# A change to a kernel

A Trainium2 kernel in raw Bass. Each change is traced through the code before it is run; then its result is given, and at the end why.

## The inputs

From the reference program:

~~~python
D_MODEL = 1024
BATCH = 1
SEQ = 1024
DEPTH = 1
DEC_BATCH = 8
DEC_SEQ = 4
PAST_LEN = 8192
PAGE_SIZE = 128
POOL_WIDTH = D_MODEL // 2
POOL_WINDOWS = (2, 4, 8, 16)
N_POOL_GROUPS = len(POOL_WINDOWS)
POOL_GROUP = POOL_WIDTH // N_POOL_GROUPS
POOL_PAD = max(POOL_WINDOWS) - 1
N_HEADS = 8
N_KV_HEADS = 2
HEAD_DIM = 64
GQA_GROUP = N_HEADS // N_KV_HEADS
ATTN_WIDTH = N_HEADS * HEAD_DIM
WINDOW = 128
ATTN_BLOCK = 128
D_FF = 4 * D_MODEL
RMS_EPS = 1e-6
NEG_INF = -1e30
IN_SIZES = (POOL_WIDTH, ATTN_WIDTH, N_KV_HEADS * HEAD_DIM, N_KV_HEADS * HEAD_DIM, D_MODEL, D_MODEL)
IN_SPLITS = tuple(int(s) for s in np.cumsum(IN_SIZES)[:-1])
IN_WIDTH = int(sum(IN_SIZES))
kernel_name = "hybrid_pool_swa_gated_decoder_step"
_drawn_inputs = setup_inputs
def setup_inputs(seed: int = 0) -> dict:
    key = jax.random.key(seed)
    ks = jax.random.split(key, 24)
    f32 = jnp.float32
    nrm = lambda k, shape, s: jax.random.normal(k, shape, f32) * s
    return {
        "x_prompt": nrm(ks[0], (BATCH, SEQ, D_MODEL), 1.0),
        "x_sample": nrm(ks[1], (DEC_BATCH, DEC_SEQ, D_MODEL), 1.0),
        "cache_k": nrm(ks[2], (DEPTH, DEC_BATCH, WINDOW, N_KV_HEADS, HEAD_DIM), 1.0),
        "cache_v": nrm(ks[3], (DEPTH, DEC_BATCH, WINDOW, N_KV_HEADS, HEAD_DIM), 1.0),
        "state_pool": nrm(ks[4], (DEPTH, DEC_BATCH, POOL_PAD, POOL_WIDTH), 1.0),
        "c_prompt": nrm(ks[5], (BATCH, D_MODEL), 1.0),
        "c_sample": nrm(ks[6], (DEC_BATCH, D_MODEL), 1.0),
        "w_ada": nrm(ks[7], (DEPTH, D_MODEL, 6 * D_MODEL), 0.5 * D_MODEL ** -0.5),
        "b_ada": nrm(ks[8], (DEPTH, 6 * D_MODEL), 0.01),
        "norm1_g": 1.0 + nrm(ks[9], (DEPTH, D_MODEL), 0.05),
        "w_in": nrm(ks[10], (DEPTH, D_MODEL, IN_WIDTH), D_MODEL ** -0.5),
        "w_pool": nrm(ks[11], (DEPTH, N_POOL_GROUPS, POOL_GROUP, POOL_GROUP), POOL_GROUP ** -0.5),
        "pool_scale": 1.0 + nrm(ks[12], (DEPTH, POOL_WIDTH), 0.1),
        "attn_sinks": nrm(ks[13], (DEPTH, N_HEADS), 1.0),
        "w_a": nrm(ks[14], (DEPTH, POOL_WIDTH, D_MODEL), POOL_WIDTH ** -0.5),
        "w_b": nrm(ks[15], (DEPTH, ATTN_WIDTH, D_MODEL), ATTN_WIDTH ** -0.5),
        "w_out": nrm(ks[16], (DEPTH, D_MODEL, D_MODEL), D_MODEL ** -0.5),
        "norm2_g": 1.0 + nrm(ks[17], (DEPTH, D_MODEL), 0.05),
        "w_up": nrm(ks[18], (DEPTH, D_MODEL, D_FF), D_MODEL ** -0.5),
        "w_down": nrm(ks[19], (DEPTH, D_FF, D_MODEL), D_FF ** -0.5),
        "final_g": 1.0 + nrm(ks[20], (D_MODEL,), 0.05),
    }
def setup_inputs(seed=0):
    import zlib
    import numpy as np
    out = dict(_drawn_inputs(seed))
    spreads = {}
    factors = {'b_ada': 3.522, 'pool_scale': 3.581, 'attn_sinks': 8.0, 'norm2_g': 2.732}
    for name, (base, spread) in spreads.items():
        noise = np.random.default_rng([zlib.crc32(name.encode()), seed]).standard_normal(out[name].shape)
        drawn = base * np.exp(spread * noise) if base else spread * noise
        out[name] = __import__('jax').numpy.asarray(drawn.astype(out[name].dtype))
    for name, factor in factors.items():
        out[name] = (out[name] * factor).astype(out[name].dtype)
    return out
~~~

## The kernel

This version passes the check below. Parts that the changes do not touch are left out, as marked.

~~~python
import concourse.bass as bass
from concourse import mybir
from contextlib import ExitStack
F32 = mybir.dt.float32
F32R = mybir.dt.float32r
ALU = mybir.AluOpType
ACT = mybir.ActivationFunctionType
AX = mybir.AxisListType
P = 128
D = 1024
DK = D // P
TP = 1024
NB, NT = 8, 4
TS = NB * NT
T = TP + TS
TW = (384, 384, 288)
TC = (0, 384, 768)
TM = max(TW)
BLK = TP // P
HD, NH, NKV = 64, 8, 2
G = NH // NKV
# ... lines 22 to 24 left out
NG = 4
PAD = 15
NMOD = 6 * DK
NC = 1 + NB
CW = 32
SK = NB * WIN + TS
EPS = 1e-6
SCALE = HD ** -0.5
Q0, U0, KZ, VZ = 0, 4, 8, 9
Z_ROW = (KZ, VZ, 0, 1, 2, 3, 4, 5, 6, 7)
N_Z, N_G, N_AB, N_O, N_F = 10, 16, 8, 8, 64
W_Z = 0
W_P = W_Z + N_Z
W_G = W_P + 1
W_AB = W_G + N_G
W_O = W_AB + N_AB
W_F = W_O + N_O
N_W = W_F + N_F
def unit_dmas(u):
# ... lines 44 to 49 stand in the diff
    if value > 0:
        eng.wait_ge(sem, value)
class Chain:
    def __init__(self, eng, sem):
        self.eng, self.sem, self.k = eng, sem, 0
    def step(self, ins):
        self.k += 1
        ins.then_inc(self.sem, 1)
        self.eng.wait_ge(self.sem, self.k)
class Banks:
    def __init__(self):
        self.n, self.of = [0] * 8, {}
    def take(self, bank, name):
        n = self.n[bank]
        self.n[bank] += 1
        self.of[name] = (bank, n)
        return n
def hybrid_decoder_step(nc, a, outs):
    y_p, y_s, nk_p, nv_p, npool_p, nk_s, nv_s, npool_s = outs
    ctx = ExitStack()
    with ctx:
        def sem(name):
            return ctx.enter_context(nc.semaphore(name))
# ... lines 73 to 75 left out
        def at(name, offset, shape, dt=F32):
            size = 4
            for s in shape[1:]:
                size *= s
            assert offset % 32 == 0 and offset + size <= arena_bytes, (name, offset, size)
            return nc.alloc_sbuf_tensor_at(name, shape, dt, offset=arena_at + offset)
        ROW = 4 * T
        RA, RB, RC, RD = 0, 8 * ROW, 16 * ROW, 32 * ROW
        RE = RC + 10 * ROW
# ... lines 85 to 98 left out
        mod = small("mod", [P, NMOD, NC])
        vec = small("vec", [P, 68])
        ident = small("ident", [P, P])
        ones = small("ones", [P, P])
        gain1 = small("gain1", [P, DK, NC])
        gain2 = small("gain2", [P, DK, NC])
        pool_s = small("pool_s", [P, NG, NB, PAD + NT])
# ... lines 106 to 136 left out
        h_hi = at("h_hi", RA, [P, DK, T], F32R)
        h_lo = at("h_lo", RB, [P, DK, T], F32R)
# ... lines 139 to 145 left out
        xT = at("xT", RC, [P, DK, T])
# ... lines 147 to 153 left out
        w0_hi = at("w0_hi", RC + 8 * ROW, [P, DK, P], F32R)
        w0_lo = at("w0_lo", RC + 8 * ROW + 4096, [P, DK, P], F32R)
        c_row = at("c_row", RE, [P, D])
# ... lines 157 to 165 stand in the diff
        vc = at("vc", RE + 4096, [P, NB, P])
        bias_s = at("bias_s", RE + 8192, [P, NKV, SK])
        vs_lo = at("vs_lo", RE, [P, NB, P], F32R)
        vs_hi = at("vs_hi", RE + 8192, [P, NB, P], F32R)
        kv_out = at("kv_out", RE + 20480, [P, 512])
        qs_hi = at("qs_hi", RE + 22528, [P, 4, TS], F32R)
        qs_lo = at("qs_lo", RE + 23040, [P, 4, TS], F32R)
        vn_hi = at("vn_hi", RE + 23552, [P, P], F32R)
        vn_lo = at("vn_lo", RE + 24064, [P, P], F32R)
        pr = at("pr", RE, [P, 2, G, 2 * P])
# ... lines 176 to 182 stand in the diff
        pst_hi = at("pst_hi", RD + 17408, [P, 9, P], F32R)
        pst_lo = at("pst_lo", RD + 22016, [P, 9, P], F32R)
        q_hi = at("q_hi", RD, [P, 4, P], F32R)
        q_lo = at("q_lo", RD + 2048, [P, 4, P], F32R)
# ... lines 187 to 205 left out
        psum = ctx.enter_context(nc.psum_tensor("psum", [P, 8, 512], F32))
        gates_d = nc.dram_tensor("gates_scratch", [8, P, 2, T], F32, kind="Internal").ap()
        xT_d = nc.dram_tensor("xT_scratch", [P, DK, T], F32, kind="Internal").ap()
        ready = [sem(f"ready{b}") for b in range(8)]
        free = [sem(f"free{b}") for b in range(8)]
        w_in = [sem("w_in0"), sem("w_in1")]
        w_hi_done, w_lo_done = sem("w_hi_done"), sem("w_lo_done")
        c_in, v_in, s_in, tab_in = sem("c_in"), sem("v_in"), sem("s_in"), sem("tab_in")
        const_done, c_sig, c_silu, pad_done = sem("const_done"), sem("c_sig"), sem("c_silu"), sem("pad_done")
# ... lines 215 to 223 stand in the diff
        kv_copied, ks_hi_done, ks_done, qs_done, vs_done = sem("kv_copied"), sem("ks_hi_done"), sem("ks_done"), sem("qs_done"), sem("vs_done")
        ss_nmax, ss_exp, ss_p, pst_hi_done = sem("ss_nmax"), sem("ss_exp"), sem("ss_p"), sem("pst_hi_done")
        qk_hi_done, qk_lo_done = sem("qk_hi_done"), sem("qk_lo_done")
        nmax_done, exp_done, p_done = sem("nmax_done"), sem("exp_done"), sem("p_done")
        g_saved = [sem("g_saved0"), sem("g_saved1")]
        d_hi_done, d_lo_done = sem("d_hi_done"), sem("d_lo_done")
        s_hi_done, s_lo_done = sem("s_hi_done"), sem("s_lo_done")
# ... lines 231 to 241 left out
        take, turn = banks.take, banks.of
# ... lines 243 to 245 left out
        def weights(u):
# ... lines 247 to 254 left out
            slot = u % 2 if u < W_P else (u - 1) % 2
# ... lines 256 to 264 left out
        def _(pe):
            mm = nc.tensor.matmul
# ... lines 267 to 270 left out
            def tile(name, bank, t, u, xhi, xlo, ks=range(DK)):
                whi, wlo = weights(u)
                wait(pe, free[bank], take(bank, name))
                for k in ks:
# ... lines 275 to 292 stand in the diff
                n = 3 if g < 2 else 2
                last = mm(psum[:, g, 0:n * P], ones[:, :], diag1[:, 3 * g:3 * g + n, :], start=True, stop=True)
                if g == 2:
                    last = mm(psum[:, g, n * P:TW[2]], ones[0:TS, :], diag1[0:TS, BLK, 0:TS], start=True, stop=True)
                last.then_inc(ready[g], 1)
            for b in range(BLK + 1):
                rows = P if b < BLK else TS
                pe.wait_ge(x_land[b], 16)
                for hf in range(2):
                    bank = 4 + 2 * (b % 2) + hf
                    wait(pe, free[bank], take(bank, ("x", b, hf)))
                    for q in range(4):
# ... lines 305 to 344 stand in the diff
                        last = mm3(psum[:, 3 * s + t, 0:TW[t]], weights(s)[0][:, k, :], weights(s)[1][:, k, :], h_hi[:, k, cols(t)], h_lo[:, k, cols(t)], k == 0, k == DK - 1)
# ... lines 346 to 353 stand in the diff
                    if hf == 0:
                        pe.wait_ge(kvc_in, 32)
                    for q in range(4):
                        last = nc.tensor.transpose(psum[:, 3 + hf, q * P:(q + 1) * P], kc[:, 4 * hf + q, :], ident[:, :])
                    last.then_inc(ready[3 + hf], 1)
                wait(pe, free[5], take(5, "kv"))
# ... lines 360 to 370 left out
            def sample_probs(kv):
                pe.wait_ge(ss_p, kv + 1)
                for q, bank in enumerate((4, 5, 3)):
# ... lines 374 to 377 left out
                    last.then_inc(ready[bank], 1)
            def sample_weigh(kv):
                for q in range(3):
                    copied(("st", kv, q))
                pe.wait_ge(vs_done, 1)
                wait(pe, free[6], take(6, ("so", kv)))
                for c in range(NB):
# ... lines 385 to 401 stand in the diff
                        sample_scores(0)
                    if i == 16:
# ... lines 404 to 429 left out
            def turn_probs(i, kv):
                pe.wait_ge(p_done, 2 * i + kv + 1)
                for kk in ([1] if i == 0 else [0, 1]):
                    bank = 3 + 2 * kv + kk
                    wait(pe, free[bank], take(bank, ("pt", i, kv, kk)))
                    for c in range(G):
                        last = nc.tensor.transpose(psum[:, bank, c * P:(c + 1) * P], pr[:, kv, c, kk * P:(kk + 1) * P], ident[:, :])
                    last.then_inc(ready[bank], 1)
# ... lines 438 to 448 left out
            def pool_map(g):
                pe.wait_ge(w_lo_done, W_P + 1)
                pe.wait_ge(d_lo_done, g + 1)
                for t in range(3):
                    wait(pe, free[t], take(t, ("pool", g, t)))
                    mm3(psum[:, t, 0:TW[t]], wp_hi[:, g, :], wp_lo[:, g, :], d_hi[:, cols(t)], d_lo[:, cols(t)], True, True).then_inc(ready[t], 1)
            for i in range(BLK):
                u = W_G + 2 * i
                turn_values(i)
                scores(i)
# ... lines 459 to 474 stand in the diff
                    for g in range(NG):
                        last = nc.tensor.transpose(psum[0:PAD, 3, g * P:(g + 1) * P], pool_last[:, g, :], ident[:, :])
                    last.then_inc(ready[3], 1)
                    wait(pe, free[4], take(4, "pool_tail"))
                    for g in range(NG):
                        last = nc.tensor.transpose(psum[0:NB * PAD, 4, g * P:(g + 1) * P], pool_tail[:, g, :], ident[:, :])
                    last.then_inc(ready[4], 1)
# ... lines 482 to 577 left out
                    tile(("last", t, j), j % 3, t, W_F + f, ff_hi, ff_lo)
# ... lines 579 to 584 left out
        def _(act):
            fn = nc.scalar.activation
            def there(name):
                bank, n = turn[name]
                act.wait_ge(ready[bank], n + 1)
                return free[bank]
# ... lines 591 to 593 left out
            def split_hi(u):
                act.wait_ge(w_in[u % 2], landed(u))
                if held_before(u) is not None:
                    there(last_of[held_before(u)])
                fn(weights(u)[0][:, 0:(NG if u == W_P else DK), :], w_raw[u % 2][:, 0:(NG if u == W_P else DK), :], ACT.Copy).then_inc(w_hi_done, 1)
            act.dma_start(c_row[0:1, :], a["c_prompt"]).then_inc(c_in, 16)
            act.dma_start(c_row[1:NC, :], a["c_sample"]).then_inc(c_in, 16)
            for r0, n, name in ((0, NMOD, "b_ada"), (NMOD, DK, "norm1_g"), (NMOD + DK, DK, "norm2_g"), (NMOD + 2 * DK, NG, "pool_scale")):
                act.dma_start(v_row[r0:r0 + n, :], a[name].rearrange("o (j p) -> (o j) p", p=P)).then_inc(v_in, 16)
            act.dma_start(s_row[0:NB * PAD, :], a["state_pool"][0].rearrange("b r c -> (b r) c")).then_inc(s_in, 16)
            act.dma_start(sink_p[:, :], a["attn_sinks"][0].partition_broadcast(P)).then_inc(tab_in, 16)
            for g in range(G):
                act.dma_start(sink_s[g * TS:(g + 1) * TS, :], a["attn_sinks"][0].rearrange("(v g) -> g v", g=G)[g].partition_broadcast(TS), allow_slow_non_contiguous=True).then_inc(tab_in, 16)
# ... lines 607 to 618 stand in the diff
                    done = there(("x", b, hf))
                    fn(xT[:, 4 * hf:4 * hf + 4, b * P:b * P + n], psum[:, 4 + 2 * (b % 2) + hf, :].rearrange("p (j c) -> p j c", c=P)[:, :, 0:n], ACT.Copy).then_inc(done, 1)
# ... lines 621 to 647 stand in the diff
                fn(z[:, Z_ROW[u], cols(t)], psum[:, turn["z", u, t][0], 0:TW[t]], ACT.Copy).then_inc(done, 1)
            for u in range(2):
# ... lines 650 to 656 stand in the diff
                fn(ps[:, kv, :], ps[:, kv, :], ACT.Exp, bias=nmx[:, kv, 0:1], accum_out=rsum[:, kv, 0:1])
# ... lines 658 to 671 stand in the diff
                        fn(ks_hi[:, 0:NB * WIN].rearrange("p (b k) -> p b k", b=2), psum[:, 3:5, :], ACT.Copy).then_inc(ks_hi_done, 1)
                        fn(ks_hi[:, NB * WIN:SK], z[:, KZ, TP:T], ACT.Copy).then_inc(ks_hi_done, 1)
                        done = there("kv")
                        fn(kv_out[:, 0:256], psum[:, 5, 0:256], ACT.Copy).then_inc(kv_copied, 1)
                        fn(kv_out[0:TS, 256:512], psum[0:TS, 5, 256:512], ACT.Copy).then_inc(done, 1)
# ... lines 677 to 693 left out
            def gate_copy(i, which, t):
                done = there(("g", W_G + 2 * i + which, t))
                wait(act, g_saved[which], 16 * i)
                fn(g_out[:, which, cols(t)], psum[:, t, 0:TW[t]], ACT.Copy).then_inc(done, 1)
# ... lines 698 to 703 left out
            def pt_copy(i, kv):
                kk0 = 1 if i == 0 else 0
                if i:
                    there(("o", i - 1))
                for kk in range(kk0, 2):
                    done = there(("pt", i, kv, kk))
                    fn(pT[:, kv, kk, :], psum[:, 3 + 2 * kv + kk, :], ACT.Copy).then_inc(done, 1)
            for i in range(BLK):
                u = W_G + 2 * i
                split_hi(u + 1)
                done = there(("v", i))
                fn(v_tok[:, i % 2, :], psum[:, 7, 0:P], ACT.Copy).then_inc(done, 1)
                exps(i, 0)
# ... lines 717 to 731 stand in the diff
                        fn(z[:, U0 + i - 1, cols(t)], psum[:, t, 0:TW[t]], ACT.Identity, scale=vec[:, NMOD + 2 * DK + i - 1:NMOD + 2 * DK + i]).then_inc(done, 1)
                if i < 4:
# ... lines 734 to 739 stand in the diff
                    done = there("pool_tail")
                    fn(pools_out[0:NB * PAD, :], psum[0:NB * PAD, 4, :], ACT.Copy).then_inc(done, 1)
            def gate_sig(j):
                act.wait_ge(g_back[j % 2], 16 * (j // 2 + 1))
                fn(g_in[:, j % 2, :, :], g_in[:, j % 2, :, :], ACT.Sigmoid).then_inc(sig_done, 1)
# ... lines 745 to 747 left out
            for k in range(4):
                fn(a_hi[:, k, :], z[:, U0 + k, :], ACT.Copy).then_inc(s_hi_done, 1)
            freed(("o", BLK - 1))
            for k in range(4):
# ... lines 752 to 758 stand in the diff
                    split_hi(W_AB + j + 1)
# ... lines 760 to 767 stand in the diff
                fn(h2_hi[:, j, TC[t]:TC[t] + n], nrm2[:, j % 2, 0:n], ACT.Identity, bias=mod[:, 3 * DK + j, 0:1]).then_inc(n2_hi, 1)
            def r2_copy(t):
                done = there(("R2", t))
                fn(R[:, cols(t)], psum[:, 7, 0:TW[t]], ACT.Copy).then_inc(done, 1)
# ... lines 772 to 836 left out
        def _(dve):
            tt, ts_, stt = nc.vector.tensor_tensor, nc.vector.tensor_scalar, nc.vector.scalar_tensor_tensor
            ch = Chain(dve, dve_c)
            def f(t):
                return t.bitcast(F32)
            def there(name):
                bank, n = turn[name]
                dve.wait_ge(ready[bank], n + 1)
                return free[bank]
# ... lines 846 to 874 left out
            dve.wait_ge(const_done, 4)
            for b in range(9):
# ... lines 877 to 879 left out
                if b in (4, 7):
                    dve.wait_ge(rms_done, b // 3)
# ... lines 882 to 897 stand in the diff
                dve.wait_ge(n_hi, j + 1)
                stt(h_lo[:, j, 0:TP], nrm[:, j % 2, :], mod[:, j, 0:1], f(h_hi[:, j, 0:TP]), ALU.add, ALU.subtract).then_inc(h_done, 1)
            for hf in range(2):
                freed(("x", 7, hf))
# ... lines 902 to 915 stand in the diff
                u = z[:, U0 + g, :]
                for t in range(3):
                    freed(("z", 6 + g, t))
                us = u[:, TP:T].rearrange("p (b t) -> p b t", t=NT)
                ch.step(nc.vector.tensor_copy(pool_last[:, g, :], u[:, TP - PAD:TP]))
                ch.step(nc.vector.tensor_copy(pool_s[:, g, :, PAD:PAD + NT], us))
                cur, cur_s, lag = u[:, 0:TP], pool_s[:, g, :, :], 1
                bufs, bufs_s = [win_a, win_b], [win_sa, win_sb]
                while lag < w:
                    new, new_s = bufs[0][:, :], bufs_s[0][:, :, :]
                    bufs.reverse()
                    bufs_s.reverse()
                    tt(new[:, lag:TP], cur[:, lag:TP], cur[:, 0:TP - lag], ALU.add)
                    nc.vector.tensor_copy(new[:, 0:lag], cur[:, 0:lag])
                    ch.step(tt(new_s[:, :, 2 * lag - 1:], cur_s[:, :, 2 * lag - 1:], cur_s[:, :, lag - 1:PAD + NT - lag], ALU.add))
                    cur, cur_s, lag = new, new_s, 2 * lag
                ch.step(tt(cur[:, 0:16], cur[:, 0:16], inv_cnt[:, g, :], ALU.mult))
                tt(u[:, 0:16], cur[:, 0:16], u[:, 0:16], ALU.subtract)
                stt(u[:, 16:TP], cur[:, 16:TP], 1.0 / w, u[:, 16:TP], ALU.mult, ALU.subtract)
                stt(us, cur_s[:, :, PAD:PAD + NT], 1.0 / w, us, ALU.mult, ALU.subtract).then_inc(pool_done, 1)
                dve.wait_ge(pool_done, g + 1)
# ... lines 937 to 947 left out
            def sample_norm(kv):
# ... lines 949 to 951 left out
                ts_(ps[:, kv, :], ps[:, kv, :], rden[:, kv, 0:1], None, ALU.mult).then_inc(ss_p, 1)
            def sample_probs_lo(kv):
# ... lines 954 to 957 left out
                tt(pst_lo[0:TS, NB, :], psum[0:TS, 3, 0:P], f(pst_hi[0:TS, NB, :]), ALU.subtract).then_inc(done3, 1)
            dve.wait_ge(tab_in, 16 * 6)
# ... lines 960 to 968 stand in the diff
                            done = free[turn["kc", hf][0]]
                            tt(ks_lo[:, 512 * hf:512 * hf + 512], psum[:, 3 + hf, :], f(ks_hi[:, 512 * hf:512 * hf + 512]), ALU.subtract).then_inc(done, 1)
                        tt(ks_lo[:, NB * WIN:SK], z[:, KZ, TP:T], f(ks_hi[:, NB * WIN:SK]), ALU.subtract).then_inc(ks_done, 1)
                        dve.wait_ge(bs_in, 16)
# ... lines 973 to 1013 left out
            for i in range(BLK):
# ... lines 1015 to 1017 left out
                split_lo(u + 1)
                soft_b(i, 0)
# ... lines 1020 to 1031 stand in the diff
                dve.wait_ge(s_hi_done, k + 1)
                src, hi, lo = (z[:, U0 + k, :], a_hi[:, k, :], a_lo[:, k, :]) if k < 4 else (z[:, Q0 + k - 4, :], o_hi[:, k - 4, :], o_lo[:, k - 4, :])
                tt(lo, src, f(hi), ALU.subtract).then_inc(s_lo_done, 1)
# ... lines 1035 to 1049 left out
            def add_gated(name, j, t, gate_chunk, res):
# ... lines 1051 to 1053 left out
                c0 = TC[t]
# ... lines 1055 to 1160 left out
        def _(pool):
            tt = nc.gpsimd.tensor_tensor
            cp = nc.gpsimd.tensor_copy
            ch = Chain(pool, pool_c)
            def f(t):
                return t.bitcast(F32)
            def there(name):
                bank, n = turn[name]
                pool.wait_ge(ready[bank], n + 1)
            def freed(name):
                bank, n = turn[name]
                pool.wait_ge(free[bank], n + 1)
            ch.step(nc.gpsimd.memset(ident[:, :], 0.0))
            nc.gpsimd.affine_select(out=ident[:, :], in_=ident[:, :], compare_op=ALU.not_equal, fill=1.0, base=0, pattern=[[-1, P]],
                                    channel_multiplier=1).then_inc(const_done, 1)
            nc.gpsimd.memset(c_pad[:, :, :], 0.0).then_inc(const_done, 1)
# ... lines 1177 to 1185 stand in the diff
                if g == 2:
                    last = tt(ssq[0:TS, BLK:BLK + 1], rms[0:TS, BLK:BLK + 1], half[0:TS, 0:1], ALU.pow)
# ... lines 1188 to 1191 left out
            def norm_samples(src, gain, dst_hi, dst_lo, shift, j0, j1, done):
                def v(t):
                    return t.rearrange("p j (b t) -> p j b t", t=NT)
                j, n = slice(j0, j1), j1 - j0
                smp, flat = smp_t[:, j, :, :], smp_t[:, j, :, :].rearrange("p j b t -> p j (b t)")
                ch.step(tt(smp, v(src[:, j, TP:T]), gain[:, j, 1:NC].unsqueeze(3).to_broadcast([P, n, NB, NT]), ALU.mult))
                ch.step(tt(flat, flat, R[:, TP:T].unsqueeze(1).to_broadcast([P, n, TS]), ALU.mult))
                ch.step(tt(smp, smp, mod[:, shift + j0:shift + j1, 1:NC].unsqueeze(3).to_broadcast([P, n, NB, NT]), ALU.add))
                ch.step(cp(dst_hi[:, j, TP:T], flat))
                tt(dst_lo[:, j, TP:T], flat, f(dst_hi[:, j, TP:T]), ALU.subtract).then_inc(done, 1)
# ... lines 1202 to 1210 stand in the diff
            freed("kv")
            ch.step(cp(vn_hi[0:TS, :], kv_out[0:TS, 3 * P:4 * P]))
# ... lines 1213 to 1215 left out
            pool.wait_ge(kvc_in, 32)
            ch.step(cp(vs_hi[:, :, :], vc[:, :, :]))
            tt(vs_lo[:, :, :], vc[:, :, :], f(vs_hi[:, :, :]), ALU.subtract).then_inc(vs_done, 1)
# ... lines 1219 to 1248 left out
        def _(sp):
            def there(name):
                bank, n = turn[name]
                sp.wait_ge(ready[bank], n + 1)
# ... lines 1253 to 1260 left out
            def load_unit(u):
# ... lines 1262 to 1282 left out
                else:
                    g, j = (u - W_F) // 16, (u - W_F) % 16
                    if j < 8:
                        whole(u, a["w_up"][0][:, (8 * g + j) * P:(8 * g + j + 1) * P])
                    else:
# ... lines 1288 to 1327 stand in the diff
            freed("kv")
            sp.dma_start(nk_p[0, 0].rearrange("w h d -> w (h d)"), kv_out[:, 0:P]).then_inc(sent_kv, 16)
            sp.dma_start(nv_p[0, 0].rearrange("w h d -> w (h d)"), kv_out[:, P:2 * P]).then_inc(sent_kv, 16)
            for new, c in ((nk_s, 2 * P), (nv_s, 3 * P)):
                for b in range(NB):
                    sp.dma_start(new[0, b, WIN - NT:WIN].rearrange("w h d -> w (h d)"), kv_out[b * NT:(b + 1) * NT, c:c + P]).then_inc(sent_kv, 16)
# ... lines 1334 to 1396 left out
def _shape_tables(np):
# ... lines 1398 to 1401 left out
    row = np.arange(P)
# ... lines 1403 to 1429 left out
~~~

## The check

Each version is built for the chip and then run in the instruction-level simulator with its race detector on. The run must end, and the outputs must be finite and agree with the reference within bounds. A version can fail by a data race, a semaphore race, a deadlock, NaN or inf, wrong values, a read of memory that it has not written, or a refusal by the build. The simulator fills memory that was never written with NaN and refuses most reads of bytes that still belong to an earlier tile.

## Change 1, to the kernel above

~~~diff
--- before.py
+++ after.py
@@ -44,6 +44,10 @@
     if 2 <= u < 6:
         return 2
     return 3 if W_AB <= u < W_O else 1
+REST_SLOT = (0, 1, 0, 1, 0, 1, 1, 1)
+REST_AT = {2: 0, 4: 1, 6: 2, 8: 3, 10: 4, 12: 5, 15: 6, 18: 7}
+def rest_landed(n):
+    return 16 * REST_SLOT[:n + 1].count(REST_SLOT[n])
 def landed(u):
     return 16 * sum(unit_dmas(v) for v in range(u % 2, u + 1, 2))
 def wait(eng, sem, value):
@@ -157,9 +161,8 @@
         c_sil = at("c_sil", RE + 4096, [P, D])
         nrm = at("nrm", RE, [P, 2, TP])
         diag1 = at("diag1", RE + 12288, [P, 9, P])
-        ada_row = at("ada_row", RE + 16896, [P, 2, 2 * P])
+        ada_row = at("ada_row", RE + 16896, [P, 2, P])
         c_pad = at("c_pad", RE + 18944, [P, DK, CW])
-        fold = at("fold", RE + 19968, [P, NC])
         v_row = at("v_row", RE + 20480, [P, P])
         s_row = at("s_row", RE + 20992, [P, PW])
         kc = at("kc", RE, [P, NB, P])
@@ -176,7 +179,7 @@
         pT = at("pT", RE + 8192, [P, NKV, 2, G * P])
         d_hi = at("d_hi", RE + 16384, [P, T], F32R)
         d_lo = at("d_lo", RE + 20608, [P, T], F32R)
-        ada_p = [at(f"ada_p{s}", RD + 1024 + 8192 * s, [P, DK, 2 * P]) for s in range(4)]
+        ada_p = [at(f"ada_p{s}", RD + 17408 * s, [P, DK, 4 * P]) for s in range(2)]
         ks_hi = at("ks_hi", RD, [P, SK], F32R)
         ks_lo = at("ks_lo", RD + 4224, [P, SK], F32R)
         ps = at("ps", RD + 8448, [P, 2, SK])
@@ -215,9 +218,9 @@
         x_land = [sem(f"x_land{b}") for b in range(9)]
         x_sq, xt_saved = sem("x_sq"), sem("xt_saved")
         ms_done, rms_done, diag_done = sem("ms_done"), sem("rms_done"), sem("diag_done")
-        ada_in = [sem(f"ada_in{s}") for s in range(4)]
+        ada_in = [sem(f"ada_in{s}") for s in range(2)]
         ada_rest = [sem(f"ada_rest{s}") for s in range(2)]
-        fold_done, gain_done = sem("fold_done"), sem("gain_done")
+        gain_done = sem("gain_done")
         n_tmp, n_hi, h_done, hs_done = sem("n_tmp"), sem("n_hi"), sem("h_done"), sem("hs_done")
         kvc_in, bs_in, bp_in, sent, sent_kv = sem("kvc_in"), sem("bs_in"), sem("bp_in"), sem("sent"), sem("sent_kv")
         pool_done, tail_done = sem("pool_done"), sem("tail_done")
@@ -275,18 +278,19 @@
                     last = mm3(psum[:, bank, 0:TW[t]], whi[:, k, :], wlo[:, k, :], xhi[:, k - ks[0], cols(t)], xlo[:, k - ks[0], cols(t)], k == ks[0], k == ks[-1])
                 last.then_inc(ready[bank], 1)
                 last_of[u] = name
+            def turn_vectors():
+                pe.wait_ge(c_silu, 1)
+                take(3, "cv")
+                for j in range(DK):
+                    nc.tensor.transpose(psum[:, 3, 16 * j:16 * j + NC], c_sil[0:NC, j * P:(j + 1) * P], ident[0:NC, 0:NC])
+                pe.wait_ge(v_in, 64)
+                nc.tensor.transpose(psum[:, 3, P:P + 68], v_row[0:68, :], ident[0:68, 0:68]).then_inc(ready[3], 1)
+                pe.wait_ge(s_in, 16)
+                take(2, "state")
+                for g in range(NG):
+                    last = nc.tensor.transpose(psum[:, 2, 120 * g:120 * g + 120], s_row[0:120, g * P:(g + 1) * P], ident[0:120, 0:120])
+                last.then_inc(ready[2], 1)
             pe.wait_ge(const_done, 4)
-            pe.wait_ge(c_silu, 1)
-            take(3, "cv")
-            for j in range(DK):
-                nc.tensor.transpose(psum[:, 3, 16 * j:16 * j + NC], c_sil[0:NC, j * P:(j + 1) * P], ident[0:NC, 0:NC])
-            pe.wait_ge(v_in, 64)
-            nc.tensor.transpose(psum[:, 3, P:P + 68], v_row[0:68, :], ident[0:68, 0:68]).then_inc(ready[3], 1)
-            pe.wait_ge(s_in, 16)
-            take(2, "state")
-            for g in range(NG):
-                last = nc.tensor.transpose(psum[:, 2, 120 * g:120 * g + 120], s_row[0:120, g * P:(g + 1) * P], ident[0:120, 0:120])
-            last.then_inc(ready[2], 1)
             def spread(g):
                 wait(pe, free[g], take(g, ("R", g)))
                 pe.wait_ge(diag_done, g + 1)
@@ -305,40 +309,41 @@
                         j = 4 * hf + q
                         last = nc.tensor.transpose(psum[:, bank, q * P:q * P + rows], x_in[b][0:rows, j * P:(j + 1) * P], ident[0:rows, 0:rows])
                     last.then_inc(ready[bank], 1)
+                if b == 4:
+                    turn_vectors()
                 if b in (5, 8):
                     spread(b // 3 - 1)
-            def ada_rows(name, slot, bank):
-                wait(pe, free[bank], take(bank, name))
+            def ada_rows(name, slot):
+                wait(pe, free[6], take(6, name))
                 for k in range(DK):
-                    q = k % 4
-                    last = mm(psum[CW * q:CW * q + CW, bank, 0:2 * P], c_pad[:, k, :], ada_p[slot][:, k, :], start=k < 4, stop=k >= 4)
-                last.then_inc(ready[bank], 1)
+                    for q in range(4):
+                        last = mm(psum[CW * q:CW * q + CW, 6, 0:P], c_pad[:, k, :], ada_p[slot][:, k, q * P:(q + 1) * P], start=k == 0, stop=k == DK - 1)
+                last.then_inc(ready[6], 1)
             def copied(name):
                 b, n = turn[name]
                 pe.wait_ge(free[b], n + 1)
-            def ada_fold(name, s, row, bank):
-                copied(row)
-                wait(pe, free[bank], take(bank, name))
-                for q in range(2):
-                    last = mm(psum[:, bank, 16 * q:16 * q + NC], ada_row[:, s, q * P:(q + 1) * P], fold[:, :], start=True, stop=True)
-                last.then_inc(ready[bank], 1)
+            def ada_turn(name, s, rows):
+                copied(rows)
+                wait(pe, free[7], take(7, name))
+                nc.tensor.transpose(psum[:, 7, 0:P], ada_row[:, s, :], ident[:, :]).then_inc(ready[7], 1)
+            def pair_rows(p):
+                pe.wait_ge(ada_in[p % 2], 32 * (p // 2 + 1))
+                ada_rows(("row", p), p % 2)
+            def pair_turn(p):
+                ada_turn(("turned", p), p % 2, ("row", p))
             pe.wait_ge(pad_done, 1)
-            for j in range(2):
-                pe.wait_ge(ada_in[j], 32)
-                ada_rows(("row", j), j, 6)
-                if j == 0:
-                    spread(2)
-                    pe.wait_ge(fold_done, 1)
-                ada_fold(("fold", j), j, ("row", j), 7)
-            pe.wait_ge(w_lo_done, 2)
+            pair_rows(0)
+            spread(2)
+            pair_turn(0)
             for k in range(DK):
-                if k + 2 < DK:
-                    j = k + 2
-                    pe.wait_ge(ada_in[j % 4], 32 * (j // 4 + 1))
-                    ada_rows(("row", j), j % 4, 6)
-                pe.wait_ge(h_done, k + 1)
-                pe.wait_ge(hs_done, k + 1)
+                if k in (1, 2, 4):
+                    pair_rows(k // 2 + 1)
                 for s in range(2):
+                    if k == 0:
+                        pe.wait_ge(w_lo_done, s + 1)
+                    if s == 0:
+                        pe.wait_ge(h_done, k + 1)
+                        pe.wait_ge(hs_done, k // 2 + 1)
                     for t in range(3):
                         if k == 0:
                             wait(pe, free[3 * s + t], take(3 * s + t, ("z", s, t)))
@@ -346,8 +351,8 @@
                         if k == DK - 1:
                             last.then_inc(ready[3 * s + t], 1)
                     last_of[s] = ("z", s, 2)
-                    if s == 0 and k + 2 < DK:
-                        ada_fold(("fold", k + 2), k % 2, ("row", k + 2), 7)
+                    if s == 0 and k in (1, 2, 4):
+                        pair_turn(k // 2 + 1)
             def sample_turns():
                 for hf in range(2):
                     wait(pe, free[3 + hf], take(3 + hf, ("kc", hf)))
@@ -385,17 +390,17 @@
                     mm3(psum[:, 6, 0:P], vs_hi[:, c, :], vs_lo[:, c, :], pst_hi[:, c, :], pst_lo[:, c, :], c == 0, False)
                 mm3(psum[:, 6, 0:P], vn_hi[0:TS, :], vn_lo[0:TS, :], pst_hi[0:TS, NB, :], pst_lo[0:TS, NB, :], False, True).then_inc(ready[6], 1)
             def rest_rows(n):
-                pe.wait_ge(ada_rest[n % 2], 16 * (n // 2 + 1))
-                ada_rows(("rest", n), 2 + n % 2, 6)
-            def rest_fold(n):
-                ada_fold(("rfold", n), n % 2, ("rest", n), 7)
+                pe.wait_ge(ada_rest[REST_SLOT[n]], rest_landed(n))
+                ada_rows(("rest", n), REST_SLOT[n])
+            def rest_turn(n):
+                ada_turn(("rturned", n), n % 2, ("rest", n))
             for u in range(2, N_Z):
                 for t in range(3):
                     i = 3 * (u - 2) + t
-                    if 3 <= i < 19:
-                        rest_fold(i - 3)
-                    if 2 <= i < 18:
-                        rest_rows(i - 2)
+                    if i - 1 in REST_AT:
+                        rest_turn(REST_AT[i - 1])
+                    if i in REST_AT:
+                        rest_rows(REST_AT[i])
                     if i == 12:
                         sample_turns()
                     if i == 14:
@@ -459,16 +464,16 @@
                 pe.wait_ge(w_lo_done, u + 1)
                 tile(("g", u, 0), 0, 0, u, h_hi, h_lo)
                 tile(("g", u, 1), 1, 1, u, h_hi, h_lo)
+                tile(("g", u, 2), 2, 2, u, h_hi, h_lo)
                 turn_probs(i, 0)
-                tile(("g", u, 2), 2, 2, u, h_hi, h_lo)
-                turn_probs(i, 1)
+                if 1 <= i < 5:
+                    pool_map(i - 1)
                 pe.wait_ge(w_lo_done, u + 2)
                 tile(("g", u + 1, 0), 0, 0, u + 1, h_hi, h_lo)
+                turn_probs(i, 1)
+                tile(("g", u + 1, 1), 1, 1, u + 1, h_hi, h_lo)
                 weigh(i)
-                tile(("g", u + 1, 1), 1, 1, u + 1, h_hi, h_lo)
                 tile(("g", u + 1, 2), 2, 2, u + 1, h_hi, h_lo)
-                if 1 <= i < 5:
-                    pool_map(i - 1)
                 if i == 5:
                     pe.wait_ge(tail_done, 1)
                     wait(pe, free[3], take(3, "pool_last"))
@@ -607,12 +612,13 @@
             act.dma_start(inv_cnt[:, :, :].rearrange("p g c -> p (g c)"), a["inv_count"].partition_broadcast(P)).then_inc(tab_in, 16)
             act.wait_ge(c_in, 32)
             fn(c_sil[0:NC, :], c_row[0:NC, :], ACT.Sigmoid).then_inc(c_sig, 1)
-            act.wait_ge(const_done, 4)
-            cv_free = there("cv")
-            fn(c_pad[:, :, 0:NC], psum[:, 3, 0:P].rearrange("p (j c) -> p j c", c=16)[:, :, 0:NC], ACT.Copy).then_inc(pad_done, 1)
-            fn(vec[:, :], psum[:, 3, P:P + 68], ACT.Copy).then_inc(cv_free, 1)
-            state_free = there("state")
-            fn(pool_s[:, :, :, 0:PAD], psum[:, 2, 0:480].rearrange("p (g b r) -> p g b r", g=NG, b=NB), ACT.Copy).then_inc(state_free, 1)
+            def vector_copies():
+                act.wait_ge(const_done, 4)
+                cv_free = there("cv")
+                fn(c_pad[:, :, 0:NC], psum[:, 3, 0:P].rearrange("p (j c) -> p j c", c=16)[:, :, 0:NC], ACT.Copy).then_inc(pad_done, 1)
+                fn(vec[:, :], psum[:, 3, P:P + 68], ACT.Copy).then_inc(cv_free, 1)
+                state_free = there("state")
+                fn(pool_s[:, :, :, 0:PAD], psum[:, 2, 0:480].rearrange("p (g b r) -> p g b r", g=NG, b=NB), ACT.Copy).then_inc(state_free, 1)
             def x_copy(b):
                 n = P if b < BLK else TS
                 for hf in range(2):
@@ -621,27 +627,30 @@
             def r_copy(g):
                 done = there(("R", g))
                 fn(R[:, cols(g)], psum[:, g, 0:TW[g]], ACT.Copy).then_inc(done, 1)
-            def row_copy(name, s, n):
+            def row_copy(name, s, before):
                 done = there(name)
-                if n >= 2:
-                    there(("fold", n - 2) if n < DK + 2 else ("rfold", n - 2 - DK))
-                fn(ada_row[:, s, :], psum[:, turn[name][0], 0:2 * P], ACT.Copy).then_inc(done, 1)
+                if before:
+                    there(before)
+                fn(ada_row[:, s, :], psum[:, 6, 0:P], ACT.Copy).then_inc(done, 1)
             for b in range(6):
                 x_copy(b)
+                if b == 4:
+                    vector_copies()
             r_copy(0)
             for b in range(6, 9):
                 x_copy(b)
             r_copy(1)
-            row_copy(("row", 0), 0, 0)
+            row_copy(("row", 0), 0, None)
             r_copy(2)
-            row_copy(("row", 1), 1, 1)
             split_hi(0)
-            split_hi(1)
             for k in range(DK):
+                if k in (2, 3, 5):
+                    p = (k + 1) // 2 if k > 2 else 1
+                    row_copy(("row", p), p % 2, ("turned", p - 2) if p >= 2 else None)
                 act.wait_ge(n_tmp, k + 1)
                 fn(h_hi[:, k, 0:TP], nrm[:, k % 2, :], ACT.Identity, bias=mod[:, k, 0:1]).then_inc(n_hi, 1)
-                if k + 2 < DK:
-                    row_copy(("row", k + 2), k % 2, k + 2)
+                if k == 0:
+                    split_hi(1)
             split_hi(2)
             def z_copy(u, t):
                 done = there(("z", u, t))
@@ -650,7 +659,7 @@
                 for t in range(3):
                     z_copy(u, t)
             act.wait_ge(xt_saved, 16)
-            act.wait_ge(hs_done, DK)
+            act.wait_ge(hs_done, DK // 2)
             act.wait_ge(h_done, DK)
             def sample_exp(kv):
                 act.wait_ge(ss_nmax, kv + 1)
@@ -658,14 +667,15 @@
                 fn(esk[:, kv, 0:1], dsk[:, kv, 0:1], ACT.Exp).then_inc(ss_exp, 1)
             for u in range(2, N_Z):
                 if u + 1 == W_P:
-                    there(("rest", 15))
+                    there(("rest", 7))
                 split_hi(u + 1)
                 if u == N_Z - 1:
                     split_hi(W_G)
                 for t in range(3):
                     i = 3 * (u - 2) + t
-                    if 2 <= i < 18:
-                        row_copy(("rest", i - 2), i % 2, DK + i - 2)
+                    if i in REST_AT:
+                        n = REST_AT[i]
+                        row_copy(("rest", n), n % 2, ("rturned", n - 2) if n >= 2 else ("turned", 2 + n))
                     if i == 12:
                         there(("kc", 0))
                         there(("kc", 1))
@@ -717,15 +727,8 @@
                 gate_copy(i, 0, 0)
                 exps(i, 1)
                 gate_copy(i, 0, 1)
+                gate_copy(i, 0, 2)
                 pt_copy(i, 0)
-                gate_copy(i, 0, 2)
-                pt_copy(i, 1)
-                split_hi(u + 2)
-                gate_copy(i, 1, 0)
-                done = there(("o", i))
-                fn(z[:, Q0:Q0 + G, i * P:(i + 1) * P], psum[:, 7, :].rearrange("p (c t) -> p c t", c=G), ACT.Copy).then_inc(done, 1)
-                gate_copy(i, 1, 1)
-                gate_copy(i, 1, 2)
                 if 1 <= i < 5:
                     for t in range(3):
                         done = there(("pool", i - 1, t))
@@ -734,6 +737,13 @@
                     act.wait_ge(pool_done, i + 1)
                     act.wait_ge(sent_kv, 16 * 18)
                     fn(d_hi[:, :], z[:, U0 + i, :], ACT.Copy).then_inc(d_hi_done, 1)
+                split_hi(u + 2)
+                gate_copy(i, 1, 0)
+                pt_copy(i, 1)
+                gate_copy(i, 1, 1)
+                done = there(("o", i))
+                fn(z[:, Q0:Q0 + G, i * P:(i + 1) * P], psum[:, 7, :].rearrange("p (c t) -> p c t", c=G), ACT.Copy).then_inc(done, 1)
+                gate_copy(i, 1, 2)
                 if i == 5:
                     done = there("pool_last")
                     fn(poolp_out[0:PAD, :], psum[0:PAD, 3, :], ACT.Copy).then_inc(done, 1)
@@ -752,7 +762,6 @@
                 fn(o_hi[:, k, :], z[:, Q0 + k, :], ACT.Copy).then_inc(s_hi_done, 1)
             split_hi(W_AB + 1)
             gate_sig(0)
-            gate_sig(1)
             act.wait_ge(s_lo_done, 8)
             for j in range(N_AB):
                 if j:
@@ -760,8 +769,8 @@
                 for t in range(3):
                     act.wait_ge(sum_done, 3 * j + t + 1)
                     fn(mg_hi[:, j, cols(t)], mt[:, 0, t, 0:TW[t]], ACT.Copy).then_inc(mg_hi_done, 1)
-                if j + 2 < N_AB:
-                    gate_sig(j + 2)
+                if j + 1 < N_AB:
+                    gate_sig(j + 1)
             def h2_high(t, j):
                 n = min(TW[t], TP - TC[t])
                 act.wait_ge(n2_tmp, 8 * t + j + 1)
@@ -882,16 +891,22 @@
                     diagonal(b // 3 - 1, diag1, 3 * (b // 3 - 1), diag_done)
             dve.wait_ge(rms_done, 3)
             diagonal(2, diag1, 6, diag_done)
-            def ada_add(name, c0, dc):
-                done = there(name)
-                bank, n = turn[name]
-                tt(mod[:, c0:c0 + dc + 1:dc, :], psum[:, bank, 0:32].rearrange("p (s c) -> p s c", c=16)[:, :, 0:NC],
-                   vec[:, c0:c0 + dc + 1:dc].unsqueeze(2).to_broadcast([P, 2, NC]), ALU.add).then_inc(done, 1)
-                dve.wait_ge(done, n + 1)
+            def pair_add(p):
+                done = there(("turned", p))
+                by_kind, add = mod[:, :, :].rearrange("p (a j) c -> p a j c", j=DK), vec[:, 0:NMOD].rearrange("p (a j) -> p a j", j=DK)
+                js = slice(2 * p, 2 * p + 2)
+                tt(by_kind[:, 0:2, js, :], psum[:, 7, 0:P].rearrange("p (a j c) -> p a j c", a=2, j=2)[:, :, :, 0:NC],
+                   add[:, 0:2, js].unsqueeze(3).to_broadcast([P, 2, 2, NC]), ALU.add).then_inc(done, 1)
+                dve.wait_ge(done, turn["turned", p][1] + 1)
+                stt(gain1[:, js, :], mod[:, DK + 2 * p:DK + 2 * p + 2, :], 1.0, vec[:, NMOD + 2 * p:NMOD + 2 * p + 2].unsqueeze(2).to_broadcast([P, 2, NC]), ALU.add, ALU.mult)\
+                    .then_inc(gain_done, 1)
+                dve.wait_ge(gain_done, p + 1)
+            def rest_add(n):
+                done = there(("rturned", n))
+                c = slice(2 * DK + 4 * n, 2 * DK + 4 * n + 4)
+                tt(mod[:, c, :], psum[:, 7, 0:P].rearrange("p (q c) -> p q c", q=4)[:, :, 0:NC], vec[:, c].unsqueeze(2).to_broadcast([P, 4, NC]), ALU.add).then_inc(done, 1)
+                dve.wait_ge(done, turn["rturned", n][1] + 1)
             def norm(j):
-                ada_add(("fold", j), j, DK)
-                stt(gain1[:, j, :], mod[:, DK + j, :], 1.0, vec[:, NMOD + j:NMOD + j + 1].to_broadcast([P, NC]), ALU.add, ALU.mult).then_inc(gain_done, 1)
-                dve.wait_ge(gain_done, j + 1)
                 wait(dve, h_done, j - 1)
                 stt(nrm[:, j % 2, :], xT[:, j, 0:TP], gain1[:, j, 0:1], R[:, 0:TP], ALU.mult, ALU.mult).then_inc(n_tmp, 1)
             def norm_lo(j):
@@ -902,14 +917,19 @@
                 freed(("x", 8, hf))
             for g in range(3):
                 freed(("R", g))
+            pair_add(0)
             norm(0)
             split_lo(0)
+            norm_lo(0)
             split_lo(1)
             norm(1)
-            for j in range(DK):
-                norm_lo(j)
-                if j + 2 < DK:
-                    norm(j + 2)
+            norm_lo(1)
+            for p in range(1, DK // 2):
+                pair_add(p)
+                norm(2 * p)
+                norm(2 * p + 1)
+                norm_lo(2 * p)
+                norm_lo(2 * p + 1)
             split_lo(2)
             def pool_group(g):
                 w = 2 << g
@@ -960,9 +980,8 @@
             for u in range(2, N_Z):
                 for t in range(3):
                     i = 3 * (u - 2) + t
-                    if 3 <= i < 19:
-                        n = i - 3
-                        ada_add(("rfold", n), 2 * DK + 2 * n, 1)
+                    if i - 1 in REST_AT:
+                        rest_add(REST_AT[i - 1])
                     if i == 12:
                         dve.wait_ge(ks_hi_done, 2)
                         for hf in range(2):
@@ -1020,12 +1039,12 @@
                 soft_b(i, 1)
                 if i + 1 < BLK:
                     qk_low(i + 1)
+                if i < 3:
+                    pool_group(i + 1)
                 split_lo(u + 2)
                 if i < 4:
                     dve.wait_ge(d_hi_done, i + 1)
                     tt(d_lo[:, :], z[:, U0 + i, :], f(d_hi[:, :]), ALU.subtract).then_inc(d_lo_done, 1)
-                if i < 3:
-                    pool_group(i + 1)
                 if i == 2:
                     nc.vector.tensor_copy(pool_tail[:, :, :].rearrange("p g (b r) -> p g b r", b=NB), pool_s[:, :, :, NT:PAD + NT]).then_inc(tail_done, 1)
             for k in range(8):
@@ -1177,9 +1196,6 @@
             nc.gpsimd.memset(ones[:, :], 1.0).then_inc(const_done, 1)
             nc.gpsimd.memset(half[:, :], -0.5).then_inc(const_done, 1)
             pool.wait_ge(const_done, 4)
-            ch.step(tt(fold[:, :], ident[:, 0:NC], ident[:, CW:CW + NC], ALU.add))
-            ch.step(tt(fold[:, :], fold[:, :], ident[:, 2 * CW:2 * CW + NC], ALU.add))
-            tt(fold[:, :], fold[:, :], ident[:, 3 * CW:3 * CW + NC], ALU.add).then_inc(fold_done, 1)
             def powers(g, done):
                 n = 3 if g < 2 else 2
                 last = tt(ssq[:, 3 * g:3 * g + n], rms[:, 3 * g:3 * g + n], half[:, 0:n], ALU.pow)
@@ -1202,9 +1218,9 @@
             freed(("R", 2))
             for hf in range(2):
                 freed(("x", 8, hf))
-            for j in range(DK):
-                pool.wait_ge(gain_done, j + 1)
-                norm_samples(xT, gain1, h_hi, h_lo, 0, j, j + 1, hs_done)
+            for p in range(DK // 2):
+                pool.wait_ge(gain_done, p + 1)
+                norm_samples(xT, gain1, h_hi, h_lo, 0, 2 * p, 2 * p + 2, hs_done)
             freed(("z", 5, 2))
             ch.step(cp(qs_hi[:, :, :], z[:, Q0:Q0 + G, TP:T]))
             tt(qs_lo[:, :, :], z[:, Q0:Q0 + G, TP:T], f(qs_hi[:, :, :]), ALU.subtract).then_inc(qs_done, 1)
@@ -1288,40 +1304,47 @@
                         whole(u, a["w_down"][0][g * D:(g + 1) * D, (j - 8) * P:(j - 7) * P])
             def ada_cols(c):
                 return a["w_ada"][0][:, c].rearrange("(k p) c -> p k c", p=P)
-            def load_ada(j):
-                if j >= 4:
-                    there(("row", j - 4))
-                sp.dma_start(ada_p[j % 4][:, :, 0:P], ada_cols(slice(j * P, (j + 1) * P))).then_inc(ada_in[j % 4], 16)
-                sp.dma_start(ada_p[j % 4][:, :, P:2 * P], ada_cols(slice(D + j * P, D + (j + 1) * P))).then_inc(ada_in[j % 4], 16)
+            def load_pair(p):
+                if p >= 2:
+                    there(("row", p - 2))
+                for kind in range(2):
+                    sp.dma_start(ada_p[p % 2][:, :, kind * 2 * P:(kind + 1) * 2 * P], ada_cols(slice(kind * D + 2 * p * P, kind * D + (2 * p + 2) * P))).then_inc(ada_in[p % 2], 16)
             def load_rest(n):
-                there(("row", 6 + n) if n < 2 else ("rest", n - 2))
-                sp.dma_start(ada_p[2 + n % 2][:, :, :], ada_cols(slice(2 * D + 2 * n * P, 2 * D + (2 * n + 2) * P))).then_inc(ada_rest[n % 2], 16)
+                before = [m for m in range(n) if REST_SLOT[m] == REST_SLOT[n]]
+                there(("rest", before[-1]) if before else ("row", 2 + n))
+                sp.dma_start(ada_p[REST_SLOT[n]][:, :, :], ada_cols(slice(2 * D + 4 * n * P, 2 * D + (4 * n + 4) * P))).then_inc(ada_rest[REST_SLOT[n]], 16)
             for b in range(9):
                 src = a["x_prompt"][0, b * P:(b + 1) * P, :] if b < BLK else a["x_sample"].rearrange("b t d -> (b t) d")
                 sp.dma_start(x_in[b][0:(P if b < BLK else TS), :], src).then_inc(x_land[b], 16)
-            load_ada(0)
-            load_ada(1)
+            load_pair(0)
             load_unit(0)
             load_unit(1)
-            for j in range(2, DK):
-                load_ada(j)
+            for p in range(1, 4):
+                load_pair(p)
             load_unit(2)
             for hf in range(2):
                 freed(("x", 7, hf))
                 freed(("x", 8, hf))
+            load_unit(3)
             sp.dma_start(xT_d, xT[:, :, :]).then_inc(xt_saved, 16)
-            load_unit(3)
             load_rest(0)
+            load_unit(4)
             load_rest(1)
-            for u in range(4, N_Z):
-                for n in range(max(2, 3 * (u - 4)), min(3 * (u - 4) + 3, 16)):
-                    load_rest(n)
-                if u == 6:
-                    sp.wait_ge(h_done, DK)
-                    sp.dma_start(kc[:, :, :], a["cache_k"][0].rearrange("b w h d -> w b (h d)")).then_inc(kvc_in, 16)
-                    sp.dma_start(vc[:, :, :], a["cache_v"][0].rearrange("b w h d -> w b (h d)")).then_inc(kvc_in, 16)
-                    sp.dma_start(bias_s[:, :, :], a["alibi_sample"]).then_inc(bs_in, 16)
-                load_unit(u)
+            load_unit(5)
+            load_rest(2)
+            load_unit(6)
+            load_rest(3)
+            load_rest(4)
+            load_unit(7)
+            load_rest(5)
+            sp.wait_ge(h_done, DK)
+            sp.dma_start(kc[:, :, :], a["cache_k"][0].rearrange("b w h d -> w b (h d)")).then_inc(kvc_in, 16)
+            sp.dma_start(vc[:, :, :], a["cache_v"][0].rearrange("b w h d -> w b (h d)")).then_inc(kvc_in, 16)
+            sp.dma_start(bias_s[:, :, :], a["alibi_sample"]).then_inc(bs_in, 16)
+            load_unit(8)
+            load_rest(6)
+            load_unit(9)
+            load_rest(7)
             for cache, new in ((a["cache_k"], nk_s), (a["cache_v"], nv_s)):
                 sp.dma_start(new[0, :, 0:WIN - NT].rearrange("b w h d -> b w (h d)"),
                              cache[0, :, NT:WIN].rearrange("b w h d -> b w (h d)")).then_inc(sent, 16)
~~~

### Trace

1. Hunks in order.
- `REST_SLOT`, `REST_AT`, `rest_landed`: new host tables.
- `ada_row` shrinks to [P,2,P]; `fold` goes. `ada_p` becomes two [P,8,512] slots at `RD` and `RD + 17408`; `ada_in` becomes two semaphores; `fold_done` goes.
- PE: `turn_vectors` moves after x block 4; `ada_rows` forms four quadrant groups in bank 6; `ada_turn` transposes into bank 7; pairs replace single chunks; eight rest steps replace sixteen; turn-phase tiles, `pool_map` and `turn_probs` are reordered.
- ACT: `vector_copies`, `row_copy`, `split_hi(1)`, turn-phase copies and `gate_sig` move; the `hs_done` wait becomes 4.
- DVE: `pair_add`, `rest_add`, norm order, and `pool_group` before `split_lo`.
- Pool: `fold` removed, `norm_samples` by pairs.
- SP: loads reordered.

2. Slot bytes. Each slot is 8*512*4 = 16384, so slot 0 is RD..RD+16384 and slot 1 is RD+17408..RD+33792. The old four slots were RD+1024..RD+33792. Only the first 1024 bytes at `RD` are newly used early. The later printed users there are `ks_hi` and `q_hi`; an early user in the unprinted allocations cannot be excluded.

3. Matmul layout. Group q writes partitions 32q..32q+31, columns 0..127, with `start=k == 0` and `stop=k == DK - 1`. Four groups are open in bank 6 at once; does one start clear another? The Trainium skill's PSUM page puts the zero region at bank times written quadrant, so no. `c_pad` is memset, so all 32 rows of each group are defined, and all of `ada_row`'s 128 partitions are written before the transpose.

4. Indices. Pair p loads kind 0 into columns 0..255 and kind 1 into 256..511, so q = 2*kind + jj. `rearrange("p (a j c) -> p a j c", a=2, j=2)` gives c=32, sliced to 9. The target `by_kind[:, 0:2, js, :]` is chunks 2p, 2p+1 and 8+2p, 9+2p: correct. Rest n=7 covers 5632..6144 and `mod` 44..47: correct. Only one PSUM input is used by each DVE add. Three free dims per operand fit. The `mod` reads for `gain1` follow a wait on the producer's `free[7]`.

5. The x phase. PE takes "cv" in bank 3 and "state" in bank 2 after block 4; ACT runs `vector_copies` after `x_copy(4)`. `spread(2)` takes bank 2 as turn 1 and waits `free[2]` for the state copy. DVE reads `vec` only after ("turned", p), which follows an ACT `row_copy` queued after the `vec` copy; ACT is strict FIFO. `c_sil` now lives longer; `nrm`, its first printed overlay, is written after `pair_add(0)`, hence after the c transposes. The scratch used for the squares is unprinted.

6. Pair pipeline by hand. Waits on `ada_in[p % 2]` are 32, 32, 64, 64 for p=0..3; `load_pair(2)` and `(3)` wait rows 0 and 1, so sums on one semaphore are not confused.
- Start: DVE does `pair_add(0)`, `norm(0)`, `split_lo(0)`, `norm_lo(0)`, `split_lo(1)`. ACT does `split_hi(0)`, h_hi of 0, `split_hi(1)`. PE k=0, s=0 waits `w_lo_done` 1, `h_done` 1, `hs_done` 1; s=1 waits `w_lo_done` 2. All are met without PE advancing.
- PE k=1 issues row 1; ACT copies it at its k=2 before waiting `n_tmp` 3; PE turns it after s=0; DVE then adds pair 1. No cycle.
- PE k=2 issues row 2, ACT copies at k=3; `h_done` 3 needs `norm(3)` first, whose wait is `h_done` 2, already met.
- PE k=4 issues row 3, ACT copies at k=5 before `n_tmp` 6; `h_done` 5 rests on pair 2. Closed.
`nrm` reuse: `norm(2)` waits `h_done` 1 and `norm(3)` waits 2, each after ACT read the slot, since `norm_lo` waits `n_hi`.

7. Samples. Pool now increments `hs_done` once per pair, ending at 4. PE waits k//2+1 (1,1,2,2,...,4), ACT waits `DK // 2`. Every printed waiter is adjusted. `gain_done` is likewise 4 after the last pair and Pool waits p+1.

8. Rest tables. `rest_landed` gives 16,16,32,32,48,48,64,80, matching counts per slot. Rows run at i=2,4,6,8,10,12,15,18; turns at i+1. `row_copy` reuses slot n%2 after ("turned", 2) or ("turned", 3), then ("rturned", n-2). DVE drains at i-1 in `REST_AT`, increments `free[7]`, and PE turns wait on it.

9. SP order. Does a load block one PE needs earlier? `load_rest(2)` waits rest 0 (i=2), `(3)` rest 1 (i=4), `(4)` rest 2 (i=6), `(5)` rest 3 (i=8), then kc/vc/bias, needed at i=12. `load_rest(6)` waits rest 5, issued at i=12 before `sample_turns`. Unit 9 follows and is needed at i=21; `load_rest(7)` waits rest 6 (i=15). Each printed wait points backwards. The xT save after `load_unit(3)` needs unit 1's splitting, which is early; ACT still waits `xt_saved` before units 2 onward.

10. Slot overlays. Slot 0's last read is rest 4 at i=10; `ks_hi` is written after ("kc", 1) at i=12, later on PE, whose matmuls complete in order. Slot 1 holds `pst_hi` and `pst_lo` (RD+17408..26624), and rest 7 is loaded from i=15 and read at i=18. Are the probabilities turned before i=18? The lines after `if i == 16:` are left out. Under the old slots rest 15 overlapped the end of `pst_lo` until i=17, so the passing placement was i=17 or later. If it is i=18 or later, the `rest_rows(7)` printed at the head of the iteration precedes it; i=17 would race. This stays open, with no printed line against it.

11. Turn phase. PE: three tiles of u, probs 0, `pool_map(i-1)`, tile 0 of u+1, probs 1, tile 1, `weigh`, tile 2. ACT drains in exactly that order: gates 0,1,2, `pt_copy(i, 0)`, pool copies, `d_hi`, `split_hi`, gate 0, `pt_copy(i, 1)`, gate 1, o, gate 2. `pool_map(i-1)` waits `d_lo_done` i, issued by DVE in iteration i-1. `d_hi` of i is rewritten after all three ("pool", i-1, t). ACT's `pool_done` i+1 comes from `pool_group(i)` in DVE iteration i-1. DVE's `split_lo(u + 2)` waits a `split_hi` that ACT reaches after `d_hi(i)`, whose input is ready: no cycle. At i=0 the `sent_kv` wait rests on SP sends issued after "kv", before the turns.

12. Gates. `gate_sig(j + 1)` now follows sum j, so sigmoid j+1 is issued before iteration j+1's sums; slot parity is unchanged and `g_back` waits 16*(j//2+1). ACT does not wait for a sum that needs a later sigmoid.

13. Weighing. No certain fault appears. The riskiest new access is rest 7 in slot 1 beside `pst_hi`; `rest_rows(REST_AT[i])` at the head of i=18 closes it provided the unprinted probabilities start there or later. The remaining doubts are the first 1024 bytes at `RD` and unprinted waiters, and a race would be their likeliest form. The forecast is a pass.

Verdict before the run: it passes the check (chance of passing: 80 in 100).

### Result

The version passed the check. It also gave the right result on a Trainium2 chip.

## Why change 1 passed

A near version failed with a data race:

~~~text
RaceCondition: Single-core race (core 0)
WRITE(ks_hi_154) without proper synchronization with prior op WRITE(ada_p0_152) that updates ada_rest0 to 64, but this WRITE only waited on ada_rest0 >= 48. The prior op is SDMA packets on HWDGE queue of SP (qSPDynamicHW) engines 0,1,2,3,4,5,6,7,8,9,10,11,12,13,14,15 (#40 on engine 0).
Prior Instruction I-13908 :  SP DMACopy wait:S[ready6]>=13 out=[dt.float32@ada_p0_152_set:[[4096, 128], [512, 8], [1, 512]]] in=[dt.float32@in_w_ada_dram_set+5120:[[6144, 128], [786432, 8], [1, 512]]] queue=qSPDynamicHW mode=Copy oob_is_err=True cce_op=AluOpType.bypass single_packet=False ant_dge_precooked=True  update:S[ada_rest0]+=16
[cut]
~~~

From that version to this one (the hunks that bear on the fault; 5 others are left out):

~~~diff
--- before.py
+++ after.py
@@ -45,4 +45,8 @@
         return 2
     return 3 if W_AB <= u < W_O else 1
+REST_SLOT = (0, 1, 0, 1, 0, 1, 1, 1)
+REST_AT = {2: 0, 4: 1, 6: 2, 8: 3, 10: 4, 12: 5, 15: 6, 18: 7}
+def rest_landed(n):
+    return 16 * REST_SLOT[:n + 1].count(REST_SLOT[n])
 def landed(u):
     return 16 * sum(unit_dmas(v) for v in range(u % 2, u + 1, 2))
@@ -387,6 +391,6 @@
                 mm3(psum[:, 6, 0:P], vn_hi[0:TS, :], vn_lo[0:TS, :], pst_hi[0:TS, NB, :], pst_lo[0:TS, NB, :], False, True).then_inc(ready[6], 1)
             def rest_rows(n):
-                pe.wait_ge(ada_rest[n % 2], 16 * (n // 2 + 1))
-                ada_rows(("rest", n), n % 2)
+                pe.wait_ge(ada_rest[REST_SLOT[n]], rest_landed(n))
+                ada_rows(("rest", n), REST_SLOT[n])
             def rest_turn(n):
                 ada_turn(("rturned", n), n % 2, ("rest", n))
@@ -1307,6 +1311,7 @@
                     sp.dma_start(ada_p[p % 2][:, :, kind * 2 * P:(kind + 1) * 2 * P], ada_cols(slice(kind * D + 2 * p * P, kind * D + (2 * p + 2) * P))).then_inc(ada_in[p % 2], 16)
             def load_rest(n):
-                there(("row", 2 + n) if n < 2 else ("rest", n - 2))
-                sp.dma_start(ada_p[n % 2][:, :, :], ada_cols(slice(2 * D + 4 * n * P, 2 * D + (4 * n + 4) * P))).then_inc(ada_rest[n % 2], 16)
+                before = [m for m in range(n) if REST_SLOT[m] == REST_SLOT[n]]
+                there(("rest", before[-1]) if before else ("row", 2 + n))
+                sp.dma_start(ada_p[REST_SLOT[n]][:, :, :], ada_cols(slice(2 * D + 4 * n * P, 2 * D + (4 * n + 4) * P))).then_inc(ada_rest[REST_SLOT[n]], 16)
             for b in range(9):
                 src = a["x_prompt"][0, b * P:(b + 1) * P, :] if b < BLK else a["x_sample"].rearrange("b t d -> (b t) d")
~~~

The easiest place to break was slot 0 of `ada_p`. It covers RD to RD+16384, while `ks_hi` (RD to RD+4224), `ks_lo` and most of `ps` lie on the same bytes. ACT writes `ks_hi` at i=12.

`REST_SLOT = (0, 1, 0, 1, 0, 1, 1, 1)` keeps it right. Only rests 0, 2 and 4 load slot 0, so `ada_rest[0]` ends at 48. PE waits for 48 and reads rest 4 at i=10, before `sample_turns` at i=12. ACT writes `ks_hi` only after `there(("kc", 1))`, so that write is ordered after the last load and the last read.

The near version used `n % 2`, which puts rest 6 in slot 0. The message's source offset 5120 is 2048 + 512*6, so the load is n=6. Its `ready6>=13` is rest 4's turn in bank 6: four x turns, four pair rows, then the fifth rest. That load raises `ada_rest0` to 64, and the message says that the `ks_hi` write had waited only for 48. The near version's own schedule of rest steps is not printed.

The rule, an overlay write ordered after every transfer into those bytes, comes from the message. The Trainium skill's DMA page agrees that only the full completion count means the data has landed.

The trace in hindsight. The forecast was right. Step 10 decided it: rest 4 at i=10 is slot 0's last read and `ks_hi` comes after ("kc", 1) at i=12. With step 8's count of 48 this is the ordering the near version lacked. Step 13 ranked rest 7 beside `pst_hi` above this overlay and closed it only "provided the unprinted probabilities start there or later". That part, step 2's first 1024 bytes at `RD`, and step 5's scratch for the squares rested on left-out lines. The pass shows no race found there by the detector, though it does not show which unprinted line orders them.

To carry over. When a prefetch loop with fewer, larger slots shares memory with later buffers, find the last load into each slot by number and check that the first overlay write is ordered after that load's full semaphore count and its last read.
